# A change to a kernel

A Trainium2 kernel in raw Bass. Each change is traced through the code before it is run; then its result is given, and at the end why.

## The inputs

From the reference program:

~~~python
D_MODEL = 1024
BATCH = 1
SEQ = 512
DEPTH = 1
HEAD_DIM = 64
DIL_GROUPS = ((128, 1), (512, 4), (2048, 16))
DIL_HEADS_PER_GROUP = 4
N_DIL_HEADS = DIL_HEADS_PER_GROUP * len(DIL_GROUPS)
N_SB_HEADS = 8
DIL_WIDTH = N_DIL_HEADS * HEAD_DIM
DIL_OUT_WIDTH = DIL_HEADS_PER_GROUP * HEAD_DIM
SB_WIDTH = N_SB_HEADS * HEAD_DIM
D_FF = 4 * D_MODEL
BLOCK = 128
RMS_EPS = 1e-6
NEG_INF = -1e30
IN_COLS = 3 * DIL_WIDTH + 3 * SB_WIDTH + 2 * D_MODEL
SPLITS = (DIL_WIDTH, 2 * DIL_WIDTH, 3 * DIL_WIDTH,
          3 * DIL_WIDTH + SB_WIDTH, 3 * DIL_WIDTH + 2 * SB_WIDTH, 3 * DIL_WIDTH + 3 * SB_WIDTH,
          3 * DIL_WIDTH + 3 * SB_WIDTH + D_MODEL)
CHUNK = 64
N_META = 16
EPS = 1e-6
POOL_WIDTH = 512
POOL_GROUPS = 4
POOL_GROUP_DIM = POOL_WIDTH // POOL_GROUPS
POOL_WINDOWS = (2, 4, 8, 16)
GLA_HEADS = 4
GLA_DK = 64
GLA_DV = 128
GLA_KEY = GLA_HEADS * GLA_DK
GLA_VAL = GLA_HEADS * GLA_DV
GLA_GATE_RANK = 16
GLA_TAU = 16.0
D_FF_2 = 4 * D_MODEL
def setup_inputs(seed=0):
    out = dict(first_inputs(seed))
    for name, value in second_inputs(seed + 1).items():
        if name != "x":
            out[name + "_2"] = value
    return out
def setup_inputs(seed=0):
    import zlib
    import numpy as np
    out = dict(_drawn_inputs(seed))
    spreads = {}
    factors = {'norm_mix_g': 4.122,
     'b_gate': 8.0,
     'b_gate_2': 3.797,
     'gla_norm_2': 4.107,
     'norm_mlp_g': 4.287}
    for name, (base, spread) in spreads.items():
        noise = np.random.default_rng([zlib.crc32(name.encode()), seed]).standard_normal(out[name].shape)
        drawn = base * np.exp(spread * noise) if base else spread * noise
        out[name] = __import__('jax').numpy.asarray(drawn.astype(out[name].dtype))
    for name, factor in factors.items():
        out[name] = (out[name] * factor).astype(out[name].dtype)
    return out
~~~

## The kernel

This version passes the check below. Parts that the changes do not touch are left out, as marked.

~~~python
from contextlib import ExitStack
import concourse.bass as bass
from concourse import mybir
F32 = mybir.dt.float32
F32R = mybir.dt.float32r
I32 = mybir.dt.int32
BF16 = mybir.dt.bfloat16
U32 = mybir.dt.uint32
ALU = mybir.AluOpType
ACT = mybir.ActivationFunctionType
AX_X = mybir.AxisListType.X
P = 128
DM = 1024
KT = DM // P
S1 = 512
META = 16
S2 = META + S1
ONE, ALL, REAL = 1, 2, 3
# ... lines 19 to 36 left out
G_MLP, G_FIN, G_MIX2, G_FFN2, G_FIN2, B_GATE, B_GATE2, POOL_SC, GLA_G, G_MIX, NVEC = (
# ... lines 38 to 47 left out
N_MIX, N_MERGE, N_MLP, N_HID = 0, 8, 16, 24
# ... lines 49 to 127 left out
def build(nc, d):
# ... lines 129 to 134 left out
    def weight_view(name, at, kt, cols):
        if name == "pool_mix":
            return d["w_pool_mix_2"][0].rearrange("g c e -> c g e")
        if name in ("mlp_out", "mlp_out_2"):
            c, i = at
            w = d["w_mlp_out" if name == "mlp_out" else "w_ff2_2"][0]
            return w[c * DM:(c + 1) * DM, i * 256:(i + 1) * 256].rearrange("(k p) n -> p k n", p=P)
        w = d[{"w_in": "w_in", "w_up_dil": "w_up_dil", "w_up_sb": "w_up_sb", "w_out": "w_out",
               "mlp_in": "w_mlp_in", "w_in_2": "w_in_2", "pool_out": "w_pool_out_2",
               "gla_out": "w_gla_out_2", "w_out_2": "w_out_2", "mlp_in_2": "w_ff1_2"}[name]][0]
        return w[:, at:at + cols].rearrange("(k p) n -> p k n", p=P)
    ctx = ExitStack()
    with ctx:
        def sb(name, shape, dt=F32):
            return ctx.enter_context(nc.sbuf_tensor(name, shape, dt))
        def sem(name):
            return ctx.enter_context(nc.semaphore(name))
        X = sb("X", [P, KT, S2])
        Ah, Al = sb("Ah", [P, KT, S2], F32R), sb("Al", [P, KT, S2], F32R)
        Bh, Bl = sb("Bh", [P, KT, S2], F32R), sb("Bl", [P, KT, S2], F32R)
        raw = sb("raw", [P, 2, 2 * DM])
        wh, wl = sb("wh", [P, 2, DM], F32R), sb("wl", [P, 2, DM], F32R)
# ... lines 157 to 161 left out
        vecT = sb("vecT", [P, NVEC])
# ... lines 163 to 170 left out
        ps = ctx.enter_context(nc.psum_tensor("ps", [P, 8, 512], F32))
# ... lines 172 to 194 left out
        Vs = [SQ[:, :, :].rearrange("p a b -> p (a b)")[:, 0:DM].rearrange("p (c x) -> p c x", c=4),
              F[:, :, :].rearrange("p a b -> p (a b)")[:, 0:DM].rearrange("p (c x) -> p c x", c=4)]
# ... lines 197 to 219 left out
        apad = region(12160, 2, S2)
        G2 = region(14208, 2, S1)
        reset = region(14208, PADL)
        UU = region(15232, 2, S2)
        E2 = lr = region(16288, S2)
        v2 = region(16816, 4, PADL)
        ma = region(15232, 8, S1)
        SQ2, SS2 = region(8576, 2, S1), region(9600, S2)
        gain2 = region(10128, KT)
        meta2 = region(10136, KT, META)
        msq = region(10264, KT, META)
        wsum = SQ
# ... lines 232 to 245 stand in the diff
        f_ready, hi_split, act_ready = sem("f_ready"), sem("hi_split"), sem("act_ready")
        sq_ready, ss_done = sem("sq_ready"), sem("ss_done")
        stat_done, ms_ready, sqrt_ready, rstd_ready = (
            sem("stat_done"), sem("ms_ready"), sem("sqrt_ready"), sem("rstd_ready"))
        consts_ready, pool_step = sem("consts_ready"), sem("pool_step")
        di_ready, dist_step = sem("di_ready"), sem("dist_step")
        bias_ready = sem("bias_ready")
        gain_psum, gain_ready, late_scaled = sem("gain_psum"), sem("gain_ready"), sem("late_scaled")
        vec_psum, vec_ready, halfb_ready = sem("vec_psum"), sem("vec_ready"), sem("halfb_ready")
        xt_psum, xt_copied, meta_psum, meta_copied = (
            sem("xt_psum"), sem("xt_copied"), sem("meta_psum"), sem("meta_copied"))
        vtrans_done, vnat_copied = sem("vtrans_done"), sem("vnat_copied")
        gate_done = sem("gate_done")
        scores_done, logits_done, max_done, negmax_ready, probs_ready = (
            sem("scores_done"), sem("logits_done"), sem("max_done"), sem("negmax_ready"), sem("probs_ready"))
        pt_psum, pt_copied, pv_done, rden_done, p_norm = (
            sem("pt_psum"), sem("pt_copied"), sem("pv_done"), sem("rden_done"), sem("p_norm"))
        oa_hi, oa_ready, vs_landed = sem("oa_hi"), sem("oa_ready"), sem("vs_landed")
        sb_scores, sb_rest, sb_take, sb_scan, sb_probs = (
            sem("sb_scores"), sem("sb_rest"), sem("sb_take"), sem("sb_scan"), sem("sb_probs"))
        restart_ready, futureb_ready = sem("restart_ready"), sem("futureb_ready")
        sb_pt_psum, sb_pt_copied, sb_pv = sem("sb_pt_psum"), sem("sb_pt_copied"), sem("sb_pv")
        ob_hi, ob_ready = sem("ob_hi"), sem("ob_ready")
        gain2_ready, meta_sum, meta_hi, meta_split = (
            sem("gain2_ready"), sem("meta_sum"), sem("meta_hi"), sem("meta_split"))
        sq2_ready, ss2_done, sqrt1_ready, ms1_step = (
            sem("sq2_ready"), sem("ss2_done"), sem("sqrt1_ready"), sem("ms1_step"))
        x_normed = sem("x_normed")
        zeros2_ready = sem("zeros2_ready")
        gu_psum, u_ready, u_abs, u_exp, u_ln, la_ready, bs_ready, ebe_ready = (
            sem("gu_psum"), sem("u_ready"), sem("u_abs"), sem("u_exp"), sem("u_ln"), sem("la_ready"),
            sem("bs_ready"), sem("ebe_ready"))
        vr_psum, vr_copied = sem("vr_psum"), sem("vr_copied")
        d_ready, d_abs, d_exp, qk_ready, mm_done, sc_done = (
            sem("d_ready"), sem("d_abs"), sem("d_exp"), sem("qk_ready"), sem("mm_done"), sem("sc_done"))
        kn_psum, kn_copied, kv_psum, st_done = sem("kn_psum"), sem("kn_copied"), sem("kv_psum"), sem("st_done")
        o_step, o_sq, o_ms, o_sqrt, o_rstd, o_copied, o_turned = (
            sem("o_step"), sem("o_sq"), sem("o_ms"), sem("o_sqrt"), sem("o_rstd"), sem("o_copied"),
            sem("o_turned"))
        win_done = sem("win_done")
        silu_tanh, silu_done = sem("silu_tanh"), sem("silu_done")
        y_ready, y_psum, y_copied, y_low, y_high, out_done = (
            sem("y_ready"), sem("y_psum"), sem("y_copied"), sem("y_low"), sem("y_high"), sem("out_done"))
        def dense_psum(t, kind):
            if kind == ONE:
                return ps[:, t % 2, :]
            bank = 2 * ((t + 1) % 2)
            if kind == REAL:
                return ps[:, bank, :]
            return ps[:, bank:bank + 2, 0:HALF2]
# ... lines 296 to 304 left out
        def width(kind):
            return S2 if kind == ALL else S1
        def raw_half(p_slot, half, kt, n):
            return raw[:, p_slot, 0:kt * n * P].rearrange("p (k n) -> p k n", k=kt)[
                :, :, half * P:(half + 1) * P]
        def raw_slab(t):
            p, half, kt, n = slab[t]
# ... lines 312 to 321 stand in the diff
            return ap.rearrange("p (n c r) -> p n r c", n=4, c=4)
        def by_class(ap):
            return ap.rearrange("p (c i) -> p i c", c=4)
        def oa_bank(k):
            return 7 - k % 2
# ... lines 327 to 351 left out
        NORMED, HIDDEN = {ONE: (Bh, Bl), REAL: (Ah, Al)}, {ONE: (Ah, Al), REAL: (Bh, Bl)}
        MLPS = {ONE: (T_MLP, N_HID, first_mlp), REAL: (T2_MLP, N2_HID, second_mlp)}
        block = ctx.enter_context(nc.Block())
        @block.sync
        def _(sp):
            def load_x(i):
                at = slice(i * 256, (i + 1) * 256)
                sp.dma_start(xnat[:, :, at], d["x"][0].rearrange("(a p) d -> p a d", p=P)[:, :, at])\
                  .then_inc(x_in[i], 16)
            def params():
                row = 0
                for name, n in (("norm_mlp_g", 8), ("norm_final_g", 8), ("norm_mix_2", 8),
# ... lines 364 to 366 left out
                    sp.dma_start(vrow[row:row + n, :], v.rearrange("(a b) -> a b", b=P)).then_inc(params_in, 16)
                    row += n
                sp.dma_start(mnat[0:META, :], d["meta_tokens_2"]).then_inc(params_in, 16)
                for i in range(2):
                    sp.dma_start(wgu[16 * i:16 * i + 16, :], d["w_gate_up_2"][0]).then_inc(params_in, 16)
            def load(p):
                name, at, kt, n, t = loads[p]
                if p >= 2:
                    sp.wait_ge(lo_ready, loads[p - 2][4] + loads[p - 2][3])
                view = weight_view(name, at, kt, n * P)
                sp.dma_start(raw[:, p % 2, 0:kt * n * P].rearrange("p (k n) -> p k n", k=kt), view)\
                  .then_inc(w_landed[p % 2], 16)
            def mlp_loads(which, w1, w2):
                t0, _, p0 = MLPS[which]
                with sp.Fori(0, CHUNKS - 1) as c:
                    for i in range(8):
                        sp.wait_ge(lo_ready, t0 + 16 * c + 2 * i - 2)
                        if i < 4:
                            src = w1[:, bass.ds(c * DM + i * 256, 256)]
                        else:
                            src = w2[bass.ds(c * DM, DM), (i - 4) * 256:(i - 3) * 256]
# ... lines 388 to 399 stand in the diff
                load(p)
            sp.wait_ge(vnat_copied, 6)
            for n in range(2):
                w = 32 * (n + 1)
                for g in (1, 2):
                    sp.dma_start(Vs[n][(g - 1) * w:g * w, :, :], Vna[0:w, :, g * 256:(g + 1) * 256])\
# ... lines 406 to 408 left out
            mlp_loads(ONE, d["w_mlp_in"][0], d["w_mlp_out"][0])
# ... lines 410 to 414 left out
            for a in range(4):
                sp.wait_ge(y_low, a + 1)
                sp.wait_ge(y_high, a + 1)
                sp.dma_start(d["out"][0, a * P:(a + 1) * P, :], ON[:, a, :]).then_inc(out_done, 16)
            sp.wait_ge(out_done, 64)
        @block.gpsimd
        def _(pool):
            step = 0
            def after(ins):
                nonlocal step
                step += 1
                ins.then_inc(pool_step, 1)
                pool.wait_ge(pool_step, step)
            after(pool.memset(ident[:, :], 0.0))
# ... lines 429 to 438 stand in the diff
                pool.iota(DI0[rows, :], pattern=[[-1, 256]], base=P + c, channel_multiplier=4).then_inc(di_ready, 1)
                pool.wait_ge(di_ready, 2 * c + 1)
                pool.iota(DI4[rows, :], pattern=[[-1, 128]], base=96, channel_multiplier=1).then_inc(di_ready, 1)
                pool.wait_ge(di_ready, 2 * c + 2)
            pool.tensor_copy(identb[:, :], ident[:, :]).then_inc(futureb_ready, 1)
# ... lines 444 to 446 left out
            def add_squares(norm, kind):
                w = width(kind)
                pool.wait_ge(stat_done, norm)
                for m in range(KT - 1):
                    f = 8 * (norm - 1) + m
                    pool.wait_ge(sq_ready, f + 1)
                    if m == 0:
                        pool.tensor_copy(SS[:, 0:w], SQ[:, f % 2, 0:w]).then_inc(ss_done, 1)
# ... lines 455 to 461 stand in the diff
                    v = masks[64 * h:64 * h + 64, i, :].rearrange("p (a b) -> p a b", b=b)
                    after(pool.affine_select(out=v, in_=v, compare_op=ALU.is_ge, fill=0.0, base=0,
                                             pattern=[[-b, CH // b], [0, b]], channel_multiplier=1))
                    after(pool.affine_select(out=v, in_=v, compare_op=ALU.is_ge, fill=0.0, base=b - 1,
# ... lines 466 to 469 left out
            add_squares(1, ONE)
            pool.wait_ge(act_ready, N_MERGE + 8)
# ... lines 472 to 477 left out
            g2 = vecT[:, G_MIX2:G_MIX2 + KT]
            pool.tensor_tensor(gain2, vecT[:, G_FIN:G_FIN + KT], g2, ALU.mult)
            pool.tensor_tensor(meta2, X[:, :, 0:META], g2.unsqueeze(2).to_broadcast([P, KT, META]), ALU.mult)\
                .then_inc(gain2_ready, 1)
            after(pool.tensor_tensor(msq, X[:, :, 0:META], X[:, :, 0:META], ALU.mult))
            after(pool.tensor_tensor(msq[:, 0:4, :], msq[:, 0:4, :], msq[:, 4:8, :], ALU.add))
            after(pool.tensor_tensor(msq[:, 0:2, :], msq[:, 0:2, :], msq[:, 2:4, :], ALU.add))
            pool.tensor_tensor(SS2[:, 0:META], msq[:, 0, :], msq[:, 1, :], ALU.add).then_inc(meta_sum, 1)
            pool.wait_ge(stat_done, 2)
            for m in range(KT - 1):
# ... lines 488 to 495 left out
                if m == 0:
                    pool.tensor_copy(SS2[:, META:S2], SQ2[:, 0, :]).then_inc(ss2_done, 1)
                else:
                    pool.wait_ge(ss2_done, m)
                    pool.tensor_tensor(SS2[:, META:S2], SS2[:, META:S2], SQ2[:, m % 2, :], ALU.add)\
                        .then_inc(ss2_done, 1)
            done = 0
            for g in range(4):
# ... lines 504 to 509 left out
                for k in range(g + 1):
                    s = 2 ** k
                    nxt = wsum[:, k % 2, 0:S2]
                    lo = 2 * s - 1 if k < g else META
                    pool.tensor_tensor(nxt[:, lo:], cur[:, lo:], cur[:, lo - s:S2 - s], ALU.add)\
                        .then_inc(win_done, 1)
                    done += 1
                    pool.wait_ge(win_done, done)
                    cur = nxt
            add_squares(3, REAL)
            add_squares(4, REAL)
# ... lines 521 to 528 stand in the diff
                p, half, kt, n = slab[t]
                if half == 0:
                    act.wait_ge(w_landed[p % 2], 16 * (p // 2 + 1))
                if t >= 2:
                    act.wait_ge(slab_done, t - 1)
                if t == T2_LR:
                    act.activation(lr_slab(0), raw_slab(t)[:, :, 0:16], ACT.Copy).then_inc(hi_ready, 1)
                else:
                    act.activation(w_slab(wh, t % 2, kt), raw_slab(t), ACT.Copy).then_inc(hi_ready, 1)
            def split(n, dst, src):
                act.wait_ge(f_ready, staged(n))
                act.activation(dst, src, ACT.Copy).then_inc(hi_split, 1)
            def square(norm, m, kind):
# ... lines 542 to 544 left out
                src = X[:, m, S2 - width(kind):S2]
                act.activation(SQ[:, f % 2, 0:width(kind)], src, ACT.Square).then_inc(sq_ready, 1)
            def feed(norm, n, m, col, kind, dst=None, ready=None):
                if ready is not None:
                    ready()
                if m == KT - 1:
                    square(norm, m, kind)
                act.activation((Ah if dst is None else dst)[:, m, 0:width(kind)], X[:, m, S2 - width(kind):S2],
                               ACT.Copy, scale=vecT[:, col + m:col + m + 1]).then_inc(hi_split, 1)
                if m < KT - 1:
                    square(norm, m, kind)
# ... lines 556 to 562 left out
            def mlp_chunk(which, c, last):
                t0, n0, p0 = MLPS[which]
                w = width(which)
                for j in range(16):
                    t = t0 + j
                    def weights():
                        if last and j >= 14:
                            convert(t + 16 * c + 2)
                        else:
                            i = (j + 2) // 2
                            if j % 2 == 0:
                                act.wait_ge(w_landed[(p0 + i) % 2], (p0 + i) // 2 * 16 + 16 + 64 * c)
                            act.wait_ge(slab_done, t + 16 * c + 1)
                            act.activation(w_slab(wh, t % 2, KT), raw_half((p0 + i) % 2, j % 2, KT, 2), ACT.Copy)\
                               .then_inc(hi_ready, 1)
                    if j < 7:
                        weights()
                    if j < 8:
                        act.wait_ge(f_ready, staged(n0) + 8 * c + j)
                        act.activation(HIDDEN[which][0][:, j, 0:w], F[:, (n0 + j) % 2, 0:w], ACT.Copy)\
                           .then_inc(hi_split, 1)
                    elif last:
                        m = j - 8
                        act.wait_ge(evac_done, t + 16 * c + 1)
                        square(2 if which == ONE else 4, m, which)
                        if which == ONE:
                            x = X[:, m, META:S2]
# ... lines 590 to 593 left out
                            act.activation(SQ2[:, m % 2, :], x, ACT.Square, scale=vecT[:, G_FIN + m:G_FIN + m + 1])\
                               .then_inc(sq2_ready, 1)
                            act.activation(Bh[:, m, META:S2], x, ACT.Copy, scale=gain2[:, m:m + 1])\
                               .then_inc(hi_split, 1)
                            if m == 0:
                                act.activation(Bh[:, :, 0:META], meta2, ACT.Copy).then_inc(meta_hi, 1)
                        else:
                            act.activation(Y[:, m, :], X[:, m, META:S2], ACT.Copy,
                                           scale=vecT[:, G_FIN2 + m:G_FIN2 + m + 1]).then_inc(y_ready, 1)
                            if m == 4:
                                act.wait_ge(y_psum, 4)
                                for a in range(4):
                                    act.activation(ON[:, a, 0:512], ps[:, Y_BANKS[a], :], ACT.Copy)\
                                       .then_inc(y_copied, 1)
                    if j >= 7:
                        weights()
            def mlp(which):
                with act.Fori(0, CHUNKS - 1) as c:
                    mlp_chunk(which, c, False)
                mlp_chunk(which, CHUNKS - 1, True)
# ... lines 614 to 649 stand in the diff
                act.wait_ge(vtrans_done, i + 1)
                act.activation(dst, ps[:, 6 + i % 2, :].rearrange("p (a b) -> p a b", a=4), ACT.Copy)\
                   .then_inc(vnat_copied, 1)
            for t in range(T_QKV_A + 3, T_GATE_A):
                convert(t + 1)
                if t == T_QKV_A + 9:
                    act.wait_ge(vec_ready, 1)
                    act.activation(halfb[:, :], vecT[:, B_GATE:B_GATE + 16], ACT.Copy, scale=0.5)\
# ... lines 658 to 661 left out
            convert(T_GATE_A + 1)
# ... lines 663 to 673 left out
            def dil_copy(u):
# ... lines 675 to 679 left out
                act.activation(PT[:, :, 0:ncol], ps[:, 4:6, 0:ncol], ACT.Copy).then_inc(pt_copied, 1)
            def dil_scale(u):
# ... lines 682 to 684 left out
                for b in range(2):
                    x = 2 * u + b
                    act.activation(Lg[u % 2][:, b, 0:ncol], Lg[u % 2][:, b, 0:ncol], ACT.Copy,
                                   scale=stat[:, 3, x:x + 1]).then_inc(p_norm, 1)
            def oa_hi_copy(k):
                act.wait_ge(pv_done, 2 * k + 2)
                act.activation(oa_view(Bh, 3 - k), oT_view(k), ACT.Copy).then_inc(oa_hi, 1)
            for u in range(DIL_STEPS):
                if u >= 1:
                    convert(T_GATE_A + u + 1)
# ... lines 695 to 721 left out
            def sb_copy(w):
# ... lines 723 to 726 left out
                act.activation(PTb[:, :, 0:nk], ps[:, 4:6, 0:nk], ACT.Copy).then_inc(sb_pt_copied, 1)
            def ob_hi_copy(k):
                n = 3 - k
                act.wait_ge(sb_pv, 4 * k + 4)
                act.activation(Bh[:, 2:6, n * P:(n + 1) * P],
                               ps[:, ob_bank(n), :].rearrange("p (a b) -> p a b", a=4), ACT.Copy).then_inc(ob_hi, 1)
# ... lines 733 to 751 left out
            for m in range(KT):
                if m >= 1:
                    convert(T_OUT + m + 1)
                feed(1, N_MLP + m, m, G_MLP, ONE, Bh, lambda: act.wait_ge(evac_done, T_OUT + m + 1))
# ... lines 756 to 774 left out
            def job(what):
# ... lines 776 to 778 left out
                elif kind == "v_rows":
# ... lines 780 to 784 left out
                    if h == 3:
                        act.wait_ge(vr_psum, 5)
                        act.activation(Vn[0:CH, 4, :], ps[0:CH, 6, :], ACT.Copy).then_inc(vr_copied, 1)
# ... lines 788 to 802 left out
                elif kind == "unit_mm":
                    y = what[1]
                    if U_END <= y < U_START:
                        j = y - U_END
                        act.wait_ge(kn_psum, j + 1)
                        act.activation(Kn[:, j, :], ps[:, 6 + j, :], ACT.Copy).then_inc(kn_copied, 1)
# ... lines 809 to 830 left out
            def evac(t):
# ... lines 832 to 845 left out
                elif T2_GO <= t < T2_OUT:
                    n = N2_M + t - T2_GO
                    if t == T2_GO:
                        act.wait_ge(slab_done, T2_GO)
# ... lines 850 to 862 left out
            for m in range(KT):
                convert(T2_OUT + m + 1)
                feed(3, N2_FFN + m, m, G_FFN2, REAL, Ah, lambda: act.wait_ge(evac_done, T2_OUT + m + 1))
# ... lines 866 to 876 left out
        def _(dve):
            def convert(t):
                if t >= T_END:
                    return
                kt = slab[t][2]
                dve.wait_ge(hi_ready, t + 1)
                if t == T2_LR:
                    dve.tensor_tensor(lr_slab(16), raw_slab(t)[:, :, 0:16], lr_slab(0), ALU.subtract)\
                       .then_inc(lo_ready, 1)
                else:
                    dve.tensor_tensor(w_slab(wl, t % 2, kt), raw_slab(t), w_slab(wh, t % 2, kt), ALU.subtract)\
                       .then_inc(lo_ready, 1)
            def split(n, lo, src, hi):
                dve.wait_ge(hi_split, n + 1)
                dve.tensor_tensor(lo, src, hi, ALU.subtract).then_inc(act_ready, 1)
# ... lines 892 to 897 left out
            def feed(norm, n, m, col, kind, hi=None, lo=None):
                w = width(kind)
                hi, lo = (Ah, Al) if hi is None else (hi, lo)
                if m == KT - 1 and norm >= 1:
                    add_square(norm, m, kind)
                dve.wait_ge(hi_split, n + 1)
                dve.scalar_tensor_tensor(out=lo[:, m, 0:w], in0=X[:, m, S2 - w:S2], scalar=vecT[:, col + m:col + m + 1],
                                         in1=hi[:, m, 0:w], op0=ALU.mult, op1=ALU.subtract).then_inc(act_ready, 1)
            def stats(norm):
                dve.wait_ge(stat_done, norm + 1)
                dve.tensor_scalar(RS[:, 0:S1], ps[:, 7, :], 1.0 / DM, EPS, ALU.mult, ALU.add).then_inc(ms_ready, 1)
# ... lines 909 to 911 left out
            def scaled(t, dst, kind, rows=P):
                scale = RS[0:rows, META:S2] if kind == REAL else RS[0:rows, 0:width(kind)]
                dve.wait_ge(slab_done, t + 1)
                dve.tensor_tensor(tokens(dst, kind), dense_psum(t, kind)[0:rows], tokens(scale, kind), ALU.mult)\
                   .then_inc(evac_done, 1)
            def gated(t, no, g, dst, kind):
                dve.wait_ge(slab_done, t + 1)
# ... lines 919 to 921 left out
            def add_half(t, m, kind):
                dve.wait_ge(slab_done, t + 1)
# ... lines 924 to 926 left out
            def add_residual(t, ps_t, m, kind):
                dve.wait_ge(slab_done, t + 1)
                dve.tensor_tensor(X[:, m, META:S2], X[:, m, META:S2], dense_psum(ps_t, kind), ALU.add)\
                   .then_inc(evac_done, 1)
            def mlp_chunk(which, c, last):
                t0, n0, p0 = MLPS[which]
                w = width(which)
                for j in range(16):
                    t = t0 + j
                    def weights():
                        if last and j >= 14:
                            convert(t + 16 * c + 2)
                        else:
                            dve.wait_ge(hi_ready, t + 16 * c + 3)
                            dve.tensor_tensor(w_slab(wl, t % 2, KT), raw_half((p0 + (j + 2) // 2) % 2, j % 2, KT, 2),
                                              w_slab(wh, t % 2, KT), ALU.subtract).then_inc(lo_ready, 1)
                    if j < 7:
                        weights()
                    if j < 8:
                        f = F[:, (n0 + j) % 2, 0:w]
                        dve.wait_ge(slab_done, t + 16 * c + 1)
                        dve.tensor_tensor(f, dense_psum(t, which), RS[:, 0:w], ALU.mult).then_inc(evac_done, 1)
# ... lines 949 to 951 left out
                        dve.wait_ge(hi_split, n0 + 8 * c + (j + 1))
                        dve.tensor_tensor(HIDDEN[which][1][:, j, 0:w], f, HIDDEN[which][0][:, j, 0:w], ALU.subtract)\
                           .then_inc(act_ready, 1)
                    else:
                        add_residual(t + 16 * c, t, j - 8, which)
                        if last:
                            m = j - 8
                            if m == KT - 1:
                                add_square(2 if which == ONE else 4, m, which)
                            if which == ONE:
                                if m == KT - 1:
# ... lines 963 to 965 left out
                                    dve.tensor_tensor(SS2[:, META:S2], SS2[:, META:S2], SQ2[:, m % 2, :], ALU.add)\
                                       .then_inc(ss2_done, 1)
                                dve.wait_ge(hi_split, N2_MIX + m + 1)
                                dve.scalar_tensor_tensor(out=Bl[:, m, META:S2], in0=X[:, m, META:S2],
                                                         scalar=gain2[:, m:m + 1], in1=Bh[:, m, META:S2],
                                                         op0=ALU.mult, op1=ALU.subtract).then_inc(act_ready, 1)
                                if m == 0:
                                    dve.wait_ge(meta_hi, 1)
                                    dve.tensor_tensor(Bl[:, :, 0:META], meta2, Bh[:, :, 0:META], ALU.subtract)\
# ... lines 975 to 981 left out
            def vectors_and_distances():
# ... lines 983 to 1004 left out
                dve.tensor_copy(vecT[:, 0:G_MIX], ps[:, 5, 0:G_MIX]).then_inc(vec_ready, 1)
                dve.wait_ge(meta_psum, 1)
                dve.tensor_copy(X[:, :, 0:META], ps[:, 4, 0:KT * META].rearrange("p (a b) -> p a b", a=KT))\
                   .then_inc(meta_copied, 1)
                dve.wait_ge(vec_ready, 1)
            dve.wait_ge(gain_psum, 1)
# ... lines 1011 to 1037 stand in the diff
                    dve.wait_ge(vtrans_done, i - 13)
                dst = qa[:, i, :] if i < 6 else ka[:, i - 6, :] if i < 12 else vt[:, i % 2, :]
                if i < 6:
                    return by_block(dst), src.rearrange("p (n r c) -> p n r c", n=4, c=4)
                if i in (6, 7, 12, 13):
                    return dst, src
                return by_class(dst), src.rearrange("p (i c) -> p i c", c=4)
            for t in (0, 1):
                dve.wait_ge(slab_done, t + 1)
                dve.tensor_copy(*qkv_a(t, dense_psum(t, ONE))).then_inc(evac_done, 1)
                convert(t + 2)
            dve.wait_ge(x_summed, 4)
            dve.tensor_scalar(r_x, stat[:, 4, 4:8], 1.0 / DM, EPS, ALU.mult, ALU.add).then_inc(ms_ready, 1)
# ... lines 1051 to 1062 left out
            for t in range(T_QKV_A + 3, T_GATE_A + 1):
                dve.wait_ge(slab_done, t)
                dst, src = qkv_a(t - 1, dense_psum(t - 1, ONE))
                dve.tensor_tensor(dst, src, qkv_a(t - 1, RS[:, 0:S1])[1], ALU.mult).then_inc(evac_done, 1)
                if t < T_GATE_A:
                    convert(t + 1)
# ... lines 1069 to 1135 left out
            def ob_lo(k):
                n = 3 - k
                dve.wait_ge(ob_hi, k + 1)
                dve.tensor_tensor(Bl[:, 2:6, n * P:(n + 1) * P],
                                  ps[:, ob_bank(n), :].rearrange("p (a b) -> p a b", a=4),
                                  Bh[:, 2:6, n * P:(n + 1) * P], ALU.subtract).then_inc(ob_ready, 1)
# ... lines 1142 to 1157 left out
            for m in range(KT):
# ... lines 1159 to 1161 left out
                if m >= 2:
                    dve.wait_ge(act_ready, n - 1)
# ... lines 1164 to 1178 left out
            def first_stats():
                dve.wait_ge(stat_done, 3)
                dve.tensor_scalar(RS1, ps[:, 7, :], 1.0 / DM, EPS, ALU.mult, ALU.add).then_inc(ms1_step, 1)
                dve.wait_ge(ms1_step, 1)
                dve.tensor_scalar(RS[:, META:S2], RS1, EPS, None, ALU.mult).then_inc(ms1_step, 1)
# ... lines 1184 to 1206 left out
            def evac(t):
# ... lines 1208 to 1211 left out
                elif t < T2_A:
                    dve.wait_ge(slab_done, t + 1)
                    dve.scalar_tensor_tensor(out=q2[:, t - T2_Q, :], in0=dense_psum(t, REAL), scalar=0.125,
                                             in1=RS[:, META:S2], op0=ALU.mult, op1=ALU.mult).then_inc(evac_done, 1)
# ... lines 1216 to 1222 left out
                elif t == T2_PM:
                    dve.wait_ge(slab_done, t + 1)
                    for g in range(4):
                        n = N2_PM + g
                        dve.wait_ge(act_ready, n - 1)
# ... lines 1228 to 1251 left out
                elif t < T2_OUT:
# ... lines 1253 to 1257 left out
                    if m >= 2:
                        dve.wait_ge(act_ready, n - 1)
                    dve.tensor_tensor(f, ma[:, m, :], g, ALU.add).then_inc(f_ready, 1)
            def job(what):
                kind = what[0]
                if kind == "gate_up":
                    for j in range(2):
                        dve.wait_ge(gu_psum, j + 1)
                        dve.tensor_scalar(tokens(UU[:, j, :], 2), ps[:, 4 + 2 * j:6 + 2 * j, 0:HALF2],
                                          vecT[:, B_GATE2 + j:B_GATE2 + j + 1], None, ALU.add).then_inc(u_ready, 1)
                elif kind == "decay":
                    for j in range(2):
                        dve.wait_ge(u_ln, j + 1)
                        dve.scalar_tensor_tensor(out=la[:, j, PAD:PADL], in0=UU[:, j, :], scalar=0.0, in1=E2,
                                                 op0=ALU.min, op1=ALU.subtract).then_inc(la_ready, 1)
# ... lines 1273 to 1413 left out
            dve.tensor_scalar(r_tok, ps[:, 7, 0:4], 1.0 / DM, EPS, ALU.mult, ALU.add).then_inc(ms_ready, 1)
# ... lines 1415 to 1422 left out
        def _(pe):
            def products(t_ps, slot, kt, Oh, Ol, o0, kind, k_from, k_to, ready=None, col0=0):
                h, l = w_slab(wh, slot, kt), w_slab(wl, slot, kt)
                last = None
                for k in range(k_from, k_to):
                    if ready is not None:
                        ready(k)
                    for i, (a, b) in enumerate(((h, Oh), (h, Ol), (l, Oh))):
                        start, stop = k == 0 and i == 0, k == kt - 1 and i == 2
                        if kind == ALL:
                            for half in range(2):
                                last = pe.matmul(dense_psum(t_ps, ALL)[:, half, :], a[:, k, :],
                                                 b[:, o0 + k, half * HALF2:(half + 1) * HALF2],
                                                 start=start, stop=stop)
                        else:
                            last = pe.matmul(dense_psum(t_ps, kind), a[:, k, :], b[:, o0 + k, col0:col0 + S1],
                                             start=start, stop=stop)
                return last
            def slab_start(t):
                pe.wait_ge(lo_ready, t + 1)
                if t >= 2:
                    pe.wait_ge(evac_done, t - 1)
            def full_slab(t, Oh, Ol, o0, kind, ready=None, col0=0):
                kt = slab[t][2]
                slab_start(t)
                products(t, t % 2, kt, Oh, Ol, o0, kind, 0, kt, ready, col0).then_inc(slab_done, 1)
            def split_ready(n0):
                return lambda k: pe.wait_ge(act_ready, n0 + k + 1)
# ... lines 1451 to 1456 left out
            def slab_with_stats(t, ops, kind, ready, sums):
                slab_start(t)
                products(t, t % 2, KT, *ops, 0, kind, 0, KT // 2, ready)
                sums()
                products(t, t % 2, KT, *ops, 0, kind, KT // 2, KT, ready).then_inc(slab_done, 1)
            def mlp_chunk(which, c, last):
                t0, n0, _ = MLPS[which]
                for j in range(1, 16 if last else 17):
                    t = t0 + j
                    pe.wait_ge(lo_ready, t + 16 * c + 1)
                    pe.wait_ge(evac_done, t + 16 * c - 1)
                    ready = None
                    if j == 8:
                        def ready(k):
                            pe.wait_ge(act_ready, n0 + 8 * c + (k + 1))
                    ops = HIDDEN[which] if 8 <= j < 16 else NORMED[which]
                    products(t, t % 2, KT, *ops, 0, which, 0, KT, ready).then_inc(slab_done, 1)
                    if last and which == REAL and j >= 9:
# ... lines 1475 to 1483 left out
            def mlp(which):
                norm, feed_n = (1, N_MLP) if which == ONE else (3, N2_FFN)
                slab_with_stats(MLPS[which][0], NORMED[which], which, split_ready(feed_n),
                                lambda: stats(norm))
                with pe.Fori(0, CHUNKS - 1) as c:
                    mlp_chunk(which, c, False)
# ... lines 1490 to 1502 stand in the diff
                pe.wait_ge(params_in, 16 * 12)
                pe.wait_ge(gain_ready, 1)
                pe.transpose(ps[:, 5, 0:G_MIX], vrow[0:G_MIX, :], ident[0:G_MIX, 0:G_MIX]).then_inc(vec_psum, 1)
                for m in range(KT):
                    mm = pe.transpose(ps[:, 4, m * META:(m + 1) * META], mnat[0:META, m * P:(m + 1) * P],
                                      ident[0:META, 0:META])
                mm.then_inc(meta_psum, 1)
            def warm(n):
# ... lines 1511 to 1546 stand in the diff
                for a in range(4):
                    mm = pe.transpose(ps[:, 6 + i % 2, a * P:(a + 1) * P], src[:, a * P:(a + 1) * P], ident[:, :])
                mm.then_inc(vtrans_done, 1)
            for t in range(2, T_GATE_A):
                full_slab(t, Ah, Al, 0, ONE)
                if t == 2:
                    pe.wait_ge(xt_copied, len(X_ON_DVE))
                    pe.wait_ge(xt_copied_act, len(X_ON_ACT))
# ... lines 1555 to 1686 left out
            for i in range(SB_STEPS):
                if i < 16:
# ... lines 1689 to 1692 left out
                    if i % 2:
                        mm.then_inc(slab_done, 1)
# ... lines 1695 to 1715 left out
            def first_stats():
# ... lines 1717 to 1720 left out
                pe.matmul(ps[:, 5, 0:META], ones[:, :], SS2[:, 0:META], start=True, stop=True).then_inc(stat_done, 1)
# ... lines 1722 to 1824 left out
            for t in range(T2, T2_OUT):
                if t == T2_PM:
# ... lines 1827 to 1829 left out
                    for g in range(4):
                        pe.wait_ge(act_ready, N2_POOL + g + 1)
                        for i, (a, b) in enumerate(((h, Ah), (h, Al), (l, Ah))):
                            mm = pe.matmul(pool_bank(g), a[:, g, :], b[:, g, 0:S1], start=(i == 0), stop=(i == 2))
                    mm.then_inc(slab_done, 1)
# ... lines 1835 to 1838 left out
                elif t == T2_LR:
# ... lines 1840 to 1846 left out
                    mm.then_inc(slab_done, 1)
# ... lines 1848 to 1880 left out
~~~

## The check

Each version is built for the chip and then run in the instruction-level simulator with its race detector on. The run must end, and the outputs must be finite and agree with the reference within bounds. A version can fail by a data race, a semaphore race, a deadlock, NaN or inf, wrong values, a read of memory that it has not written, or a refusal by the build. The simulator fills memory that was never written with NaN and refuses most reads of bytes that still belong to an earlier tile.

## Change 1, to the kernel above

~~~diff
--- before.py
+++ after.py
@@ -232,14 +232,16 @@
         Y = region(0, 8, S1)
         ON = region(4096, 4, DM)
         Y_BANKS = (1, 3, 4, 5)
-        X_BANKS = (2, 3, 4, 6, 7)
-        X_ON_ACT, X_ON_DVE = (1, 2, 4, 5, 7), (0, 3, 6)
+        X_BANKS = (2, 3, 4, 6, 7, 5)
+        X_ON_ACT, X_ON_DVE = (2, 3, 4, 5, 7), (0, 1, 6)
         r_tok = stat[:, 4, 0:4]
         r_x = stat[:, 4, 8:12]
         params_in, gain_in = sem("params_in"), sem("gain_in")
         x_in = [sem(f"x_in{i}") for i in range(4)]
         w_landed = [sem("w_landed0"), sem("w_landed1")]
-        w_first, xt_copied_act = sem("w_first"), sem("xt_copied_act")
+        w_first = [sem(f"w_first{i}") for i in range(3)] + [w_landed[0]]
+        w_first_hi, w_first_lo = sem("w_first_hi"), sem("w_first_lo")
+        xt_copied_act = sem("xt_copied_act")
         x_summed, x_diag = sem("x_summed"), sem("x_diag")
         hi_ready, lo_ready = sem("hi_ready"), sem("lo_ready")
         slab_done, evac_done = sem("slab_done"), sem("evac_done")
@@ -312,10 +314,10 @@
             return raw_half(p % 2, half, kt, n)
         def lr_slab(col):
             return w_slab(wh, T2_LR % 2, KT)[:, :, col:col + 16]
-        def first_raw(part):
-            return raw[:, 0, part * DM:(part + 1) * DM].rearrange("p (k t n) -> p t k n", k=4, t=2)
-        def first_weights(w, part):
-            return w[:, :, part * 512:(part + 1) * 512].rearrange("p t (k n) -> p t k n", k=4)
+        def first_raw(q):
+            return raw[:, 0, q * S1:(q + 1) * S1].rearrange("p (k t n) -> p t k n", k=2, t=2)
+        def first_weights(w, q):
+            return w[:, :, q * 256:(q + 1) * 256].rearrange("p t (k n) -> p t k n", k=2)
         def w_slab(w, slot, kt):
             return w[:, slot, 0:kt * P].rearrange("p (k n) -> p k n", k=kt)
         def by_block(ap):
@@ -388,12 +390,10 @@
                         sp.dma_start(raw[:, (p0 + i) % 2, :].rearrange("p (k n) -> p k n", k=KT),
                                      src.rearrange("(k p) n -> p k n", p=P))\
                           .then_inc(w_landed[(p0 + i) % 2], 16)
-            load_x(0)
-            load_x(1)
-            load_x(2)
-            sp.dma_start(raw[:, 0, DM:2 * DM].rearrange("p (k n) -> p k n", k=4),
-                         weight_view("w_in", 0, KT, 2 * P)[:, 4:KT, :]).then_inc(w_landed[0], 16)
-            load_x(3)
+            for q in range(4):
+                load_x(q)
+                sp.dma_start(raw[:, 0, q * S1:(q + 1) * S1].rearrange("p (k n) -> p k n", k=2),
+                             weight_view("w_in", 0, KT, 2 * P)[:, 2 * q:2 * q + 2, :]).then_inc(w_first[q], 16)
             load(1)
             params()
             for p in range(2, T_GATE_A // 2 + 3):
@@ -429,10 +429,13 @@
             pool.memset(ones[:, :], 1.0).then_inc(consts_ready, 1)
             pool.affine_select(out=ident[:, :], in_=ident[:, :], compare_op=ALU.not_equal, fill=1.0, base=0,
                                pattern=[[-1, P]], channel_multiplier=1).then_inc(consts_ready, 1)
-            def convert_first(part):
-                pool.wait_ge(w_landed[0] if part else w_first, 16)
-                pool.tensor_copy(first_weights(wh, part), first_raw(part)).then_inc(hi_ready, 1)
-            convert_first(0)
+            def convert_first(q, done):
+                pool.wait_ge(w_first[q], 16)
+                pool.tensor_copy(first_weights(wh, q), first_raw(q)).then_inc(done, 1)
+            convert_first(0, w_first_hi)
+            convert_first(1, hi_ready)
+            convert_first(2, w_first_hi)
+            convert_first(3, hi_ready)
             pool.wait_ge(consts_ready, 2)
             for c in range(4):
                 rows = slice(32 * c, 32 * c + 32)
@@ -455,7 +458,6 @@
                     else:
                         pool.wait_ge(ss_done, f)
                         pool.tensor_tensor(SS[:, 0:w], SS[:, 0:w], SQ[:, f % 2, 0:w], ALU.add).then_inc(ss_done, 1)
-            convert_first(1)
             after(pool.memset(masks[:, :, :], 1.0))
             for i, b in enumerate((32, 16, 8, 4, 2, 1)):
                 for h in range(2):
@@ -521,8 +523,6 @@
         @block.scalar
         def _(act):
             act.dma_start(grow[0:KT, :], d["norm_mix_g"][0].rearrange("(a b) -> a b", b=P)).then_inc(gain_in, 16)
-            act.dma_start(raw[:, 0, 0:DM].rearrange("p (k n) -> p k n", k=4),
-                          weight_view("w_in", 0, KT, 2 * P)[:, 0:4, :]).then_inc(w_first, 16)
             def convert(t):
                 if t >= T_END:
                     return
@@ -614,36 +614,34 @@
             act.preload_act_table(ACT.Sqrt)
             act.wait_ge(gain_ready, 1)
             def x_copy(m):
+                act.wait_ge(act_ready, N_MIX + m + 1)
+                act.activation(X[:, m, META:S2], ps[:, X_BANKS[m % 6], :], ACT.Copy).then_inc(xt_copied_act, 1)
+            def x_hi(m):
                 act.wait_ge(xt_psum, m + 1)
-                act.activation(X[:, m, META:S2], ps[:, X_BANKS[m % 5], :], ACT.Copy).then_inc(xt_copied_act, 1)
-            def x_hi(m):
-                if m in X_ON_ACT:
-                    act.wait_ge(xt_copied_act, X_ON_ACT.index(m) + 1)
-                else:
-                    act.wait_ge(xt_copied, X_ON_DVE.index(m) + 1)
-                act.activation(Ah[:, m, 0:S1], X[:, m, META:S2], ACT.Copy,
+                act.activation(Ah[:, m, 0:S1], ps[:, X_BANKS[m % 6], :], ACT.Copy,
                                scale=vecT[:, G_MIX + m:G_MIX + m + 1]).then_inc(hi_split, 1)
-            x_copy(1)
             x_hi(0)
             x_hi(1)
-            x_copy(2)
             x_hi(2)
             x_hi(3)
+            x_copy(2)
+            x_hi(4)
+            x_hi(5)
+            x_copy(3)
             x_copy(4)
-            x_hi(4)
             x_copy(5)
-            x_hi(5)
             x_hi(6)
+            x_hi(7)
             x_copy(7)
-            x_hi(7)
             for a in range(4):
-                if a == 2:
+                if a == 1:
                     convert(2)
+                if a == 3:
+                    convert(3)
                 if a >= 1:
                     act.wait_ge(x_summed, a)
                 act.activation(SQ[:, :, :].rearrange("p a b -> p (a b)")[:, 0:DM], xnat[:, a, :], ACT.Square,
                                accum_out=stat[:, 4, 4 + a:5 + a]).then_inc(x_summed, 1)
-            convert(3)
             act.wait_ge(ms_ready, 1)
             act.activation(r_x, r_x, ACT.Sqrt).then_inc(sqrt_ready, 1)
             def v_copy(i, dst):
@@ -1011,27 +1009,31 @@
             dve.tensor_copy(vecT[:, G_MIX:G_MIX + KT], ps[:, 5, 0:KT]).then_inc(gain_ready, 1)
             dve.wait_ge(gain_ready, 1)
             def x_copy(m):
-                dve.wait_ge(xt_psum, m + 1)
-                dve.tensor_copy(X[:, m, META:S2], ps[:, X_BANKS[m % 5], :]).then_inc(xt_copied, 1)
+                dve.tensor_copy(X[:, m, META:S2], ps[:, X_BANKS[m % 6], :]).then_inc(xt_copied, 1)
             def x_lo(m):
-                feed(0, N_MIX + m, m, G_MIX, ONE)
-            def convert_first(part):
-                dve.wait_ge(hi_ready, part + 1)
-                dve.tensor_tensor(first_weights(wl, part), first_raw(part), first_weights(wh, part), ALU.subtract)\
-                   .then_inc(lo_ready, 1)
+                dve.wait_ge(hi_split, N_MIX + m + 1)
+                dve.scalar_tensor_tensor(out=Al[:, m, 0:S1], in0=ps[:, X_BANKS[m % 6], :],
+                                         scalar=vecT[:, G_MIX + m:G_MIX + m + 1], in1=Ah[:, m, 0:S1],
+                                         op0=ALU.mult, op1=ALU.subtract).then_inc(act_ready, 1)
+            def convert_first(q, landed, n, done):
+                dve.wait_ge(landed, n)
+                dve.tensor_tensor(first_weights(wl, q), first_raw(q), first_weights(wh, q), ALU.subtract)\
+                   .then_inc(done, 1)
+            x_lo(0)
+            convert_first(0, w_first_hi, 1, w_first_lo)
+            x_lo(1)
+            convert_first(1, hi_ready, 1, lo_ready)
             x_copy(0)
-            x_lo(0)
-            convert_first(0)
-            x_lo(1)
-            x_copy(3)
             x_lo(2)
+            x_copy(1)
             x_lo(3)
-            convert_first(1)
+            convert_first(2, w_first_hi, 2, w_first_lo)
             x_lo(4)
-            x_copy(6)
             x_lo(5)
+            convert_first(3, hi_ready, 2, lo_ready)
             x_lo(6)
             x_lo(7)
+            x_copy(6)
             def qkv_a(t, src):
                 i = t - T_QKV_A
                 if i >= 14:
@@ -1490,13 +1492,13 @@
                 mlp_chunk(which, CHUNKS - 1, True)
             def turn_x(m):
                 pe.wait_ge(x_in[m // 2], 16)
-                if m >= 5:
-                    if m - 5 in X_ON_ACT:
-                        pe.wait_ge(xt_copied_act, X_ON_ACT.index(m - 5) + 1)
-                    else:
-                        pe.wait_ge(xt_copied, X_ON_DVE.index(m - 5) + 1)
+                if m == 5:
+                    pe.wait_ge(gain_ready, 1)
+                if m >= 6:
+                    pe.wait_ge(xt_copied, X_ON_DVE.index(m - 6) + 1)
+                    pe.wait_ge(act_ready, N_MIX + m - 6 + 1)
                 for a in range(4):
-                    mm = pe.transpose(ps[:, X_BANKS[m % 5], a * P:(a + 1) * P],
+                    mm = pe.transpose(ps[:, X_BANKS[m % 6], a * P:(a + 1) * P],
                                       xnat[:, a, m * P:(m + 1) * P], ident[:, :])
                 mm.then_inc(xt_psum, 1)
             def turn_vectors():
@@ -1511,36 +1513,60 @@
                 for _ in range(n):
                     pe.matmul(ps[:, 1, 0:P], ident[:, :], ident[:, :], start=True, stop=True)
             pe.wait_ge(consts_ready, 2)
-            warm(8)
+            warm(6)
             pe.wait_ge(gain_in, 16)
             pe.transpose(ps[:, 5, 0:KT], grow[0:KT, :], ident[0:KT, 0:KT]).then_inc(gain_psum, 1)
-            def first_slabs(t, k):
-                pe.wait_ge(lo_ready, 1 + k // 4)
-                mm = products(t, t, KT, Ah, Al, 0, ONE, k, k + 1, split_ready(N_MIX))
-                if k == KT - 1:
-                    mm.then_inc(slab_done, 1)
+            def first_product(t, k, w, x, first=False, last=False):
+                return pe.matmul(dense_psum(t, ONE), w_slab(w, t, KT)[:, k, :], x[:, k, 0:S1], start=first, stop=last)
+            def first_hh(k):
+                if k % 4 < 2:
+                    pe.wait_ge(w_first_hi, 1 + k // 4)
+                else:
+                    pe.wait_ge(hi_ready, 1 + k // 4)
+                pe.wait_ge(hi_split, N_MIX + k + 1)
+                for t in range(2):
+                    first_product(t, k, wh, Ah, first=(k == 0))
+            def first_lh(k):
+                pe.wait_ge(act_ready, N_MIX + k + 1)
+                for t in range(2):
+                    first_product(t, k, wh, Al)
+            def first_hl(k):
+                if k % 4 < 2:
+                    pe.wait_ge(w_first_lo, 1 + k // 4)
+                else:
+                    pe.wait_ge(lo_ready, 1 + k // 4)
+                for t in range(2):
+                    first_product(t, k, wl, Ah)
             turn_x(0)
             turn_x(1)
-            warm(6)
+            warm(4)
+            first_hh(0)
+            first_hh(1)
+            first_lh(0)
             turn_x(2)
             turn_x(3)
-            first_slabs(0, 0)
-            first_slabs(1, 0)
+            first_lh(1)
+            first_hl(0)
+            first_hl(1)
+            first_hh(2)
             turn_x(4)
-            first_slabs(0, 1)
             turn_x(5)
-            first_slabs(1, 1)
-            first_slabs(0, 2)
+            first_hh(3)
+            for k in (2, 3):
+                first_lh(k)
+                first_hl(k)
             turn_x(6)
-            first_slabs(0, 3)
             turn_x(7)
-            first_slabs(1, 2)
-            first_slabs(0, 4)
-            first_slabs(1, 3)
-            for k in range(5, KT):
-                first_slabs(0, k)
-            for k in range(4, KT):
-                first_slabs(1, k)
+            pe.wait_ge(w_first_lo, 2)
+            for t in range(2):
+                for k in range(4, KT):
+                    if k == 6:
+                        pe.wait_ge(lo_ready, 2)
+                    pe.wait_ge(act_ready, N_MIX + k + 1)
+                    first_product(t, k, wh, Ah)
+                    first_product(t, k, wh, Al)
+                    mm = first_product(t, k, wl, Ah, last=(k == KT - 1))
+                mm.then_inc(slab_done, 1)
             def v_turn(i, src):
                 if i >= 2:
                     pe.wait_ge(vnat_copied, i - 1)
~~~

### Trace

1. Hunks, in diff order.
 - Constants: `X_BANKS` gains bank 5 as a sixth entry. ACT copies m = 2,3,4,5,7 and DVE copies m = 0,1,6. `w_first` becomes three new semaphores plus `w_landed[0]`; `w_first_hi` and `w_first_lo` are new.
 - `first_raw`, `first_weights`: quarters q of `raw` slot 0 and of `wh`/`wl`, two k each.
 - SP: four `load_x` interleaved with four quarter weight DMAs. The ACT weight DMA is removed.
 - Pool: four `convert_first` calls early; the late one is removed.
 - ACT: `x_hi` reads PSUM, `x_copy` follows `act_ready`, and `convert(2)`, `convert(3)` move.
 - DVE: `x_lo` reads PSUM; quarter low parts; reordered copies.
 - PE: `turn_x` over six banks, and the first two slabs are split into hh, lh and hl products.

2. Quarter geometry. `raw[:, 0, q*S1:(q+1)*S1]` holds 512 columns. The DMA views it as k=2, n=256, and the source is `[:, 2*q:2*q+2, :]`. `first_raw` splits the same 512 as (k=2, t=2, n=128). `first_weights` takes columns q*256..q*256+255 of both slots, which are k = 2q and 2q+1 in `w_slab` (k*128). q=0 gives k 0,1 and q=3 gives columns 768..1023, k 6,7. All 1024 columns of both slots are written once. Each operand still has three free dims, as many as the old half view.

3. Weight semaphores. `w_first[q]` receives one 16 per DMA, and Pool waits for 16, the full count that the Trainium skill requires for landed data. `w_landed[0]` gets 16 from q=3, so `convert`'s `16 * (p // 2 + 1)` = 32 for p=2 still holds. Can p=2's load add to it before Pool's wait? `load(2)` waits `lo_ready` >= 0+2, which comes from DVE's q=3 instruction, itself after Pool's q=3. It cannot. The same wait protects `raw` slot 0: DVE's earlier quarter reads precede q=3 on its FIFO, and DVE waited on each Pool copy.

4. Counts of `hi_ready` and `lo_ready`. Pool gives `w_first_hi`=1 (q0), `hi_ready`=1 (q1), `w_first_hi`=2 (q2), `hi_ready`=2 (q3). DVE waits for precisely those values and gives `w_first_lo` 1, `lo_ready` 1, `w_first_lo` 2, `lo_ready` 2. Two increments of each old semaphore remain, so later t+1 counts are intact. Could ACT's `convert(2)` raise `hi_ready` before Pool's second? It waits `slab_done` >= 1, which follows PE's `lo_ready` >= 2, hence `hi_ready` 2. No mixed increments.

5. PE weight waits. `first_hh(0)` and `first_hh(1)`: k%4<2, `w_first_hi` >= 1, q0. `first_hh(2)`, `first_hh(3)`: `hi_ready` >= 1, q1. `first_hl` uses `w_first_lo` 1 and `lo_ready` 1 alike. For k=4,5 `pe.wait_ge(w_first_lo, 2)` covers low and, through DVE's wait, high. For k=6,7 `lo_ready` 2 covers both. Ah is covered by `hi_split` k+1 in hh, and in the loop by `act_ready`, which follows `hi_split`. hl(k) always comes after hh(k). Closed.

6. Products. For k=0..3 hh, lh and hl each occur once: hh0, hh1, lh0, lh1, hl0, hl1, hh2, hh3, then lh2, hl2, lh3, hl3. For k=4..7 the loop issues all three. `first=(k == 0)` occurs only in `first_hh(0)`, the first matmul in banks 0 and 1 after `warm(4)`, which uses bank 1 on the same engine. The Trainium skill says a first flag clears bits of its own bank only, so the transposes in banks 2–7 do not disturb the two open groups. Stop comes on wl·Ah at k=7, and `slab_done` goes to 1 then 2.

7. PSUM bank order for x. m → banks 2,3,4,6,7,5,2,3. Per m: PE transposes, `xt_psum` m+1, ACT `x_hi`, `hi_split` m+1, DVE `x_lo`, `act_ready` m+1. An ACT `x_copy` then waits `act_ready` m+1, so ACT and DVE never read one bank at once (reads against reads also collide, by the Trainium skill). DVE's copies 0, 1 and 6 follow their own `x_lo`, whose `hi_split` wait covers ACT.

8. Bank reuse. `turn_x(6)` writes bank 2 and waits `xt_copied` >= index(0)+1 = 1 and `act_ready` >= 1. `turn_x(7)` writes bank 3: `xt_copied` >= 2, `act_ready` >= 2. DVE's copy order 0,1,6 matches `X_ON_DVE`. `x_hi(0)` and `x_hi(1)` finished before the matching `x_lo`. Does bank 5 collide with the gain column? `turn_x(5)` waits `gain_ready` >= 1, set by DVE's copy from bank 5. Later, at t == 2, PE waits `xt_copied` 3 and `xt_copied_act` 5; 3 is `x_copy(6)`, after `x_lo(7)` on DVE, so x_lo(2..5) of banks 4,6,7,5 are past too. What PE issues directly after those waits is left out.

9. Deadlock trial.
 - PE passes turn 0,1; ACT hi0, hi1; DVE lo0. q0 and q1 depend only on unblocked SP DMAs. hh0, hh1, lh0 run, then turn 2,3.
 - ACT hi2, hi3, then copy2 wants `act_ready` 3: DVE's lo2 needs hi2 only. PE lh1, hl0, hl1, hh2 need `act_ready` 2, `w_first_lo` 1, `hi_ready` 1, `hi_split` 3; all are available. Turn 4,5 follow.
 - ACT hi4, hi5; copies 3,4,5 want `act_ready` 4,5,6 and DVE reaches lo5 after cf2, which needs Pool q2 only.
 - PE lh2..hl3 need `act_ready` 4 and `lo_ready` 1, then turn 6,7. ACT hi6, hi7; DVE cf3, lo6, lo7; ACT copy7 gets 8. PE's loop ends.
 No cycle.

10. Moved converts. At a==1 ACT `convert(2)` waits `w_landed[1]` 16 and `slab_done` 1; at a==3 `convert(3)` waits `slab_done` 2. Neither PE event needs `x_summed`. wh slot 0 is free once `slab_done` 1 has been reached, even though slab 1 is still running, since slab 1 uses slot 1. DVE evacuates t=0 and waits `hi_ready` 3 and 4, then `x_summed` 4. The a-loop still waits `x_summed` a before overwriting SQ. `xnat` is fully landed: `x_hi(7)` waited `xt_psum` 8, after `x_in[3]`.

11. Operand legality. `x_lo` takes one PSUM tensor, an SBUF tensor Ah and an SBUF pointer scalar; VectorE allows one PSUM tensor input. ACT may read PSUM, with vecT's gain ready by each engine's `gain_ready` wait. Pool touches only SBUF `raw` and `wh`. `x_lo` subtracts the same product as the old `feed`, since X was a plain copy of that bank.

12. X consumers. ACT's X copies precede `convert(2)` on ACT, whose `hi_ready` DVE awaits before any later use; DVE's copies precede `xt_copied` 3. Semaphores grow by four, with the names printed below the 256 on the core, of which some are reserved.

13. No fault stands. The riskiest new access is the shared reading of one x bank by ACT and DVE followed by PE's overwrite; `act.wait_ge(act_ready, N_MIX + m + 1)` and the two waits under `if m >= 6` close it. The forecast is a pass; the remaining doubt lies in left-out lines that use the same banks after t == 2.

Verdict before the run: it passes the check (chance of passing: 90 in 100).

### Result

The version passed the check. It also gave the right result on a Trainium2 chip.

## Why change 1 passed

A near version failed with a data race:

~~~text
PsumBankConflict: PSUM bank conflict (core 0): Activation READ(ps) and the earlier DVE READ(ps) both use PSUM bank 2, partitions 0-31, and nothing orders them: the earlier instruction is DVE instruction #2 and engine Activation is only synchronized with DVE instructions through #1.
Prior Instruction I-1988 : DVE TensorCopy wait:S[xt_psum]>=1 out=[dt.float32@X_set+16:[[4224, 128], [1, 512]]] in=[dt.float32@ps_set+1024:[[4096, 128], [1, 512]]]  update:S[xt_copied]++1
[cut]
~~~

From that version to this one:

~~~diff
--- before.py
+++ after.py
@@ -615,5 +615,5 @@
             act.wait_ge(gain_ready, 1)
             def x_copy(m):
-                act.wait_ge(xt_psum, m + 1)
+                act.wait_ge(act_ready, N_MIX + m + 1)
                 act.activation(X[:, m, META:S2], ps[:, X_BANKS[m % 6], :], ACT.Copy).then_inc(xt_copied_act, 1)
             def x_hi(m):
@@ -626,7 +626,7 @@
             x_hi(3)
             x_copy(2)
-            x_copy(3)
             x_hi(4)
             x_hi(5)
+            x_copy(3)
             x_copy(4)
             x_copy(5)
@@ -1010,5 +1010,4 @@
             dve.wait_ge(gain_ready, 1)
             def x_copy(m):
-                dve.wait_ge(xt_psum, m + 1)
                 dve.tensor_copy(X[:, m, META:S2], ps[:, X_BANKS[m % 6], :]).then_inc(xt_copied, 1)
             def x_lo(m):
@@ -1021,12 +1020,12 @@
                 dve.tensor_tensor(first_weights(wl, q), first_raw(q), first_weights(wh, q), ALU.subtract)\
                    .then_inc(done, 1)
-            x_copy(0)
             x_lo(0)
             convert_first(0, w_first_hi, 1, w_first_lo)
             x_lo(1)
             convert_first(1, hi_ready, 1, lo_ready)
+            x_copy(0)
             x_lo(2)
+            x_copy(1)
             x_lo(3)
-            x_copy(1)
             convert_first(2, w_first_hi, 2, w_first_lo)
             x_lo(4)
~~~

The change could most easily have broken where ACT and DVE read the same x bank. `x_hi(m)`, `x_lo(m)` and `x_copy(m)` all read `ps[:, X_BANKS[m % 6], :]`, and the PSUM skill page states that two engines on one bank and quadrant collide even when both only read.

In the passing version each pair is ordered. `x_lo(m)` waits `hi_split`, which ACT's `x_hi(m)` raises. ACT's `x_copy` waits `act.wait_ge(act_ready, N_MIX + m + 1)`, raised by DVE's `x_lo(m)`. DVE's copies 0, 1 and 6 follow their own `x_lo` in DVE's queue, so the `hi_split` wait covers them. PE's overwrites of banks 2 and 3 wait `xt_copied` and `act_ready`.

The near version placed DVE's `x_copy(0)` before `x_lo(0)`, behind only `dve.wait_ge(xt_psum, m + 1)`. ACT's `x_hi(0)` waits for the same `xt_psum` value, so both could read bank 2 at once. The message names that pair: Activation READ against the DVE TensorCopy waiting `S[xt_psum]>=1`, in bank 2. Moving `x_copy(0)` behind `x_lo(0)` removes it. The same diff changes ACT's `x_copy` wait from `xt_psum` to `act_ready`, which closes the like gap between ACT copies and `x_lo`; no message shows that second gap.

The trace in hindsight. The forecast was right. Step 7 decided it: it ordered `x_hi`, `x_lo` and both kinds of `x_copy` on each bank, the very point where the near version failed, and step 8 carried this to PE's overwrites. The counts recompute: two `hi_ready` and two `lo_ready` increments, `w_landed[0]` at 32 for slab pair 2, `xt_copied` 1 and 2 before turns 6 and 7.

Step 3's "The same wait protects `raw` slot 0" holds for all four quarters, because DVE's queue is in order and its q=3 instruction comes last.

Step 8 left open what PE issues after t == 2, and step 13 kept that doubt; it rests on left-out lines. The simulator pass settles it for the checker, and the chip gave the right result.

To carry over. When a change makes two engines read operands straight from one PSUM bank and quadrant, order every pair of accesses by different engines, reads against reads included; waiting on the same producer does not order the two readers.
